# A change to a kernel

A Trainium2 kernel in Tile. Each change is traced through the code before it is run; then its result is given, and at the end why.

## The inputs

From the reference program:

~~~python
D_MODEL = 1024
BATCH = 1
SEQ = 2048
DEPTH = 1
GRID_W = 64
CTX_LEN = 256
N_MIXERS = 2
N_A_LAYERS = (DEPTH + N_MIXERS - 1) // N_MIXERS
N_B_LAYERS = DEPTH // N_MIXERS
EPS = 1e-6
HG_EXPAND = 128
HG_HEADS = D_MODEL // HG_EXPAND
HG_DK = HG_EXPAND
HG_DV = D_MODEL // HG_HEADS
HG_F = HG_HEADS * HG_DK
CHUNK = 64
D_RNN = D_MODEL
LRU_BLOCKS = 4
LRU_BW = D_RNN // LRU_BLOCKS
LRU_CONV_W = 4
LRU_C = 8.0
D_FF = 2816
FFN_CONV_W = 3
kernel_name = "hybrid_hgrn2_rglru_convffn_prefix_dit"
_drawn_inputs = setup_inputs
def setup_inputs(seed: int = 0) -> dict:
    key = jax.random.key(seed)
    ks = iter(jax.random.split(key, 32))
    nrm = lambda shape, s: jax.random.normal(next(ks), shape, jnp.float32) * s
    D = D_MODEL
    a0 = jax.random.uniform(next(ks), (N_B_LAYERS, 2, D_RNN), jnp.float32, 0.9, 0.999)
    sig = a0 ** (1.0 / LRU_C)
    lam = jnp.log(sig) - jnp.log1p(-sig)
    return {
        "x": nrm((BATCH, SEQ, D), 1.0),
        "c": nrm((BATCH, D), 1.0),
        "ctx": nrm((BATCH, CTX_LEN, D), 1.0),
        "c_ctx": nrm((D,), 1.0),
        "w_ada": nrm((DEPTH, D, 6 * D), D ** -0.5),
        "b_ada": nrm((DEPTH, 6 * D), 0.02),
        "norm_g": 1.0 + nrm((DEPTH, 2, D), 0.02),
        "hg_w_in": nrm((N_A_LAYERS, D, 5 * D), D ** -0.5),
        "hg_lb_logits": nrm((N_A_LAYERS + 1, 2, HG_F), 0.1),
        "hg_gnorm": 1.0 + nrm((N_A_LAYERS, HG_DV), 0.02),
        "hg_w_out": nrm((N_A_LAYERS, D, D), D ** -0.5),
        "lru_w_in": nrm((N_B_LAYERS, D, 2 * D_RNN), D ** -0.5),
        "lru_conv_w": nrm((N_B_LAYERS, LRU_CONV_W, D_RNN), LRU_CONV_W ** -0.5),
        "lru_conv_b": nrm((N_B_LAYERS, D_RNN), 0.02),
        "lru_wa": nrm((N_B_LAYERS, 2, LRU_BLOCKS, LRU_BW, LRU_BW), LRU_BW ** -0.5),
        "lru_ba": nrm((N_B_LAYERS, 2, D_RNN), 0.02),
        "lru_wx": nrm((N_B_LAYERS, 2, LRU_BLOCKS, LRU_BW, LRU_BW), LRU_BW ** -0.5),
        "lru_bx": nrm((N_B_LAYERS, 2, D_RNN), 0.02),
        "lru_lambda": lam,
        "lru_w_out": nrm((N_B_LAYERS, D_RNN, D), D_RNN ** -0.5),
        "ffn_w_up": nrm((DEPTH, D, 2 * D_FF), D ** -0.5),
        "ffn_conv_w": nrm((DEPTH, FFN_CONV_W, 2 * D_FF), FFN_CONV_W ** -0.5),
        "ffn_conv_b": nrm((DEPTH, 2 * D_FF), 0.02),
        "ffn_w_down": nrm((DEPTH, D_FF, D), D_FF ** -0.5),
        "final_g": 1.0 + nrm((D,), 0.02),
    }
def setup_inputs(seed=0):
    import zlib
    import numpy as np
    out = dict(_drawn_inputs(seed))
    spreads = {}
    factors = {'ctx': 8.0,
     'c_ctx': 6.804,
     'norm_g': 3.368,
     'hg_lb_logits': 8.0,
     'hg_gnorm': 4.748,
     'ffn_conv_b': 5.261,
     'final_g': 2.82}
    for name, (base, spread) in spreads.items():
        noise = np.random.default_rng([zlib.crc32(name.encode()), seed]).standard_normal(out[name].shape)
        drawn = base * np.exp(spread * noise) if base else spread * noise
        out[name] = __import__('jax').numpy.asarray(drawn.astype(out[name].dtype))
    for name, factor in factors.items():
        out[name] = (out[name] * factor).astype(out[name].dtype)
    return out
~~~

## The kernel

This version passes the check below. Parts that the changes do not touch are left out, as marked.

~~~python
import heapq
import numpy as np
from contextlib import ExitStack
import concourse.bass as bass
import concourse.tile as tile
import concourse.bacc as bacc
from concourse import mybir
from concourse.bass_utils import run_bass_kernel_spmd
F32 = mybir.dt.float32
F32R = mybir.dt.float32r
BF16 = mybir.dt.bfloat16
U32 = mybir.dt.uint32
AF = mybir.ActivationFunctionType
OP = mybir.AluOpType
AX = mybir.AxisListType
PSUM = bass.MemoryType.PSUM
DRAM = bass.MemoryType.DRAM
D = 1024
T = 2048
TC = 256
NH = 8
KT = 8
NT = T // 128
# ... lines 24 to 26 left out
HALF = T // 2
HT = NT // 2
# ... lines 29 to 32 left out
UT = 4
NS = 4 * UT
SEG = 33
def body(ctx, tc, a, out):
    nc = tc.nc
    pe, act, dve, pool, sp = nc.tensor, nc.scalar, nc.vector, nc.gpsimd, nc.sync
    cst = ctx.enter_context(tc.tile_pool(name="cst", bufs=1))
    dr = ctx.enter_context(tc.tile_pool(name="dr", bufs=1, space=DRAM))
    m_rows = [dr.tile([1, D], F32, name=f"m_row{i}") for i in range(4)]
    stash = [dr.tile([128, 4, NH, 128], F32, name=f"stash{i}") for i in range(NT)]
    lat_d = [dr.tile([128, D], F32, name=f"lat{i}") for i in range(NT)]
    vec = cst.tile([128, V_N], F32, name="vec")
    sp.dma_start(vec, a["vecs"])
    ident = cst.tile([128, 128], F32, name="ident")
    pool.memset(ident, 1.0)
    pool.affine_select(out=ident, in_=ident, pattern=[[-1, 128]], compare_op=OP.is_equal,
                       fill=0.0, base=0, channel_multiplier=1)
    def small(name, shape=(128, 8), dt=F32):
        return cst.tile(list(shape), dt, name=name)
    mhalf = small("mhalf")
    pool.memset(mhalf, -0.5)
    def rms_scale(dst, ss, n, width):
        dve.tensor_scalar(dst, ss, 1.0 / width, EPS, OP.mult, OP.add)
        pool.tensor_tensor(dst, dst, mhalf[:, 0:n], OP.pow)
    def split(h, l, src):
        act.activation(h, src, AF.Copy)
        dve.tensor_tensor(l, src, h.bitcast(F32), OP.subtract)
# ... lines 60 to 64 left out
    decb = small("decb", (128, NH, NT))
    def pool_(stack, name, bufs=1, **kw):
        return stack.enter_context(tc.tile_pool(name=name, bufs=bufs, reuse_waits="tile", **kw))
    def is_late(h, t):
        return h == NH - 1 and t == NT - 1
    def normalize(xt, junk, stp, on_act=False):
        ss = stp.tile([128, 1], F32, name="ss", tag="ss", bufs=2)
        rs = stp.tile([128, 1], F32, name="rs", tag="rs", bufs=2)
        act.activation(junk, xt, AF.Square, accum_out=ss)
        rms_scale(rs, ss, 1, D)
        if on_act:
            act.activation(xt, xt, AF.Copy, scale=rs)
        else:
            dve.tensor_scalar(xt, xt, rs, None, OP.mult)
    def transpose_mod(xt, hm, g, psp, A, B, tag, bufs, on_act):
        tp = psp.tile([128, 4, 128], F32, name="tp", tag=tag, bufs=bufs)
        for j in range(4):
            k = g * 4 + j
            pe.transpose(tp[:, j, :], xt[:, k * 128:(k + 1) * 128], ident)
        for j in range(4):
            k = g * 4 + j
            if on_act:
                act.activation(hm[:, k, :], tp[:, j, :], AF.Identity, bias=B[:, k:k + 1],
                               scale=A[:, k:k + 1])
            else:
                dve.tensor_scalar(hm[:, k, :], tp[:, j, :], A[:, k:k + 1], B[:, k:k + 1],
                                  OP.mult, OP.add)
    ch = ctx.enter_context(ExitStack())
    rawp = pool_(ch, "rawp", 2)
# ... lines 94 to 100 stand in the diff
    fix = pool_(c1, "fix")
    gp = pool_(c1, "gp", 2)
    xp = pool_(c1, "xp")
    def place(i, shape, dt, name):
        return hp.tile(shape, dt, name=name, tag=f"place{i}", bufs=1)
    TOK = [128, UT, 2, 4, 128]
    tok = {}
    tok_d = [[dr.tile(TOK, F32, name=f"tok{u}{kh}") for kh in range(2)] for u in range(2)]
    cxt = hq.tile([128, 2, 2, 2, 4, 128], F32R, name="cxt", tag="cxt", bufs=1)
# ... lines 110 to 113 left out
    def put_tok(hm, t, kh):
        src = hm[:, 4 * kh:4 * kh + 4]
        j = t % UT
        if t < 0:
            b = cxt[:, kh, t + 2]
            split(b[:, 0], b[:, 1], src)
        elif t < HT:
            b = block(t // UT, kh)[:, j]
            split(b[:, 0], b[:, 1], src)
        else:
            b = xp.tile([128, 2, 4, 128], F32R, name="stg", tag="stg", bufs=1)
            split(b[:, 0], b[:, 1], src)
            sp.dma_start(tok_d[t // UT - 2][kh][:, j], b.bitcast(F32))
    def x_tile(xt, t):
        src, r = (a["x"], t) if t >= 0 else (a["ctx"], t + 2)
        sp.dma_start(xt, src[r * 128:(r + 1) * 128])
    def load_w(h, ty):
        raw = rawp.tile([128, D], F32, name="raw", tag="raw")
        sp.dma_start(raw, a["w_in"][h, ty])
        w = wp.tile([128, 2, KT, 128], F32R, name="w", tag="w")
        split(w[:, 0], w[:, 1], raw.rearrange("p (k n) -> p k n", k=KT))
        return w
    def new_hm():
        return xp.tile([128, KT, 128], F32, name="hm", tag="hm", bufs=1)
    def load_x(xt, t, hm=None):
        x_tile(xt, t)
        junk = hm.rearrange("p k n -> p (k n)") if hm is not None else \
            xp.tile([128, D], F32, name="junk", tag="stg", bufs=1)
        normalize(xt, junk, gp, on_act=True)
    HEAD0 = (2, 1, 3, 0)
    staged = {}
    with ExitStack() as c0:
# ... lines 146 to 148 left out
        ada = [place(i, [128, 4, D], F32, "wada") for i in range(4)]
        def early_x(t):
            tag = ("ke", "ke", "kd", "qp", "qp", "qi", "qi")[t + 2]
            staged[t] = gp.tile([128, D], F32, name="x0", tag=tag, bufs=1 if tag == "kd" else 2)
            load_x(staged[t], t)
        act.activation(sil, vec[:, V_C:V_C + 16], AF.Sigmoid)
        dve.tensor_tensor(sil, sil, vec[:, V_C:V_C + 16], OP.mult)
        for k in range(KT):
            for i in range(2):
                n = 2 * k + i
                wt = ada[n // 4][:, n % 4]
                (sp if i else act).dma_start(
                    wt, a["w_ada"][k * 128:(k + 1) * 128, i * D:(i + 1) * D])
                for n in range(2):
                    pe.matmul(mps[2 * i + n], silv[:, k, :], wt[:, n * 512:(n + 1) * 512],
                              start=k == 0, stop=k == KT - 1)
# ... lines 165 to 167 left out
        m2 = [gp.tile([2, 512], F32, name="m2", tag="qg"[n // 2], bufs=2) for n in range(4)]
        for n in range(4):
            ada_done = act.activation(m2[n], mps[n], AF.Copy)
        mt = p0s.tile([128, 16, 2], F32, name="mt")
        for j in range(16):
            pe.transpose(mt[:, j, :], m2[j // 4][:, j % 4 * 128:(j % 4 + 1) * 128],
                         ident[0:2, 0:2])
        for i in (1, 0):
            dve.tensor_tensor(B1[i], mt[:, 0:8, i], vec[:, V_BA:V_BA + 8], OP.add)
            dve.tensor_tensor(A1[i], mt[:, 8:16, i], vec[:, V_BA + 8:V_BA + 16], OP.add)
            dve.scalar_tensor_tensor(A1[i], A1[i], 1.0, vec[:, V_NG:V_NG + 8], OP.add, OP.mult)
        hms = [new_hm(),
               xp.tile([128, KT, 128], F32, name="hm", tag="xt", bufs=1),
               gp.tile([128, KT, 128], F32, name="hm", tag="S", bufs=1)]
        for g in range(2):
            for j, hm in enumerate(hms):
                t = j - 2
                m = 0 if t >= 0 else 1
                transpose_mod(staged[t], hm, g, p0s, A1[m], B1[m], "tr", 3, (g + j) % 2)
# ... lines 187 to 192 left out
        lbw = gp.tile([128, 2, 128], F32, name="lbw", tag="so", bufs=2)
# ... lines 194 to 200 left out
        pool.tensor_tensor(e2f, eb, e2f, OP.pow)
        dve.tensor_tensor(mx, e2[:, 0], e2[:, 1], OP.add)
        dve.reciprocal(mx, mx)
        dve.tensor_tensor(lb, e2[:, 0], mx, OP.mult)
        dve.tensor_tensor(oml, e2[:, 1], mx, OP.mult)
    def gate_row(g, i, bias_col, p=rawp):
        sp.dma_start(g, m_rows[i].to_broadcast([128, D]))
        b = p.tile([128, D], F32, name="raw", tag="raw")
# ... lines 209 to 220 stand in the diff
            n = 128 // blk
            pool.affine_select(out=m, in_=m, pattern=[[-blk, n], [0, blk]],
                               compare_op=OP.is_ge, fill=0.0, base=0, channel_multiplier=1)
            pool.affine_select(out=m, in_=m, pattern=[[blk, n], [0, blk]],
                               compare_op=OP.is_ge, fill=0.0, base=blk - 1, channel_multiplier=-1)
        mf, mb = [fix.tile([128, 1, 128], F32, name=n) for n in ("mf", "mb")]
        for m, s in ((mf, 1), (mb, -1)):
            pool.memset(m, 1.0)
# ... lines 229 to 234 left out
        masks = [m.bitcast(U32).to_broadcast([128, UT, 128]) for m in (mb, mf)]
        scs = [ps.tile([128, UT, 128], F32, name=f"sc{d}", tag=f"sc{d}", bufs=1)
# ... lines 237 to 251 left out
        clock = [0]
        agenda = []
        def at(when, f):
            heapq.heappush(agenda, (when, len(asked), f))
            asked.append(when)
# ... lines 257 to 260 left out
        def tick():
            clock[0] += 1
            run(clock[0])
        def acc(z, w, rs):
            for k in range(KT):
                r = rs[k // 4]
# ... lines 267 to 269 left out
                pe.matmul(z, w[:, 1, k], h, start=False, stop=k == KT - 1, skip_group_check=True)
                tick()
        def project(w, u):
            n = 2 if u is None else UT
            z = ps.tile([128, n, 128], F32, name="z", tag="pj", bufs=3)
            acc(z, w, [cxt[:, kh] if u is None else tok[u, kh] for kh in range(2)])
            return z
        def make_tok(t, xt=None):
            got = [xt]
            hms = []
            def load():
                got[0] = xp.tile([128, D], F32, name="xt", tag="xt", bufs=1)
                hms.append(new_hm())
                load_x(got[0], t, hms[0])
            def put(g):
                if not hms:
                    hms.append(new_hm())
                transpose_mod(got[0], hms[0], g, ps, A1[0], B1[0], "tr", 1, g)
# ... lines 288 to 290 left out
        def gates(d, h, u, z):
            ns = 8 if u is None else NS
            F = Fs[1 if u is None else u][:, d, 0:ns, 1:SEG]
            zv = z.rearrange("p j (c t) -> p (j c) t", t=32)
            act.activation(F, zv[:, :, 31::-1] if d else zv, AF.Sigmoid)
            j = (1 - d) * NH + h
            act.activation(F, F, AF.Identity, bias=lb[:, j:j + 1], scale=oml[:, j:j + 1])
        def swish(z, tag):
            x = gp.tile([128, UT, 128], F32, name=tag, tag=tag, bufs=2)
            act.activation(x, z, AF.Sigmoid)
            dve.tensor_tensor(x, z, x, OP.mult)
            return x
        def factors(h, u, t0, q):
# ... lines 304 to 306 left out
            S = gp.tile([128, 2, NS, SEG], F32, name="S", tag="S", bufs=1)[:, :, 0:ns]
            flat = lambda x: x.rearrange("p c t -> p (c t)")
            for d in range(2):
                dve.tensor_tensor_scan(flat(S[:, d]), flat(F[:, d]), flat(d1[:, 0:ns]), 0.0,
                                       OP.mult, OP.max)
            def mid(name, shape=(2, NS, 32), bufs=2):
                return gp.tile([128, *shape], F32, name=name, tag=name, bufs=bufs)
# ... lines 314 to 322 left out
            pool.tensor_tensor(pre[:, :, :, 2], pre[:, :, :, 1], tot[:, :, :, 1], OP.mult)
            pool.tensor_tensor(pre[:, :, :, 3], pre[:, :, :, 2], tot[:, :, :, 2], OP.mult)
            pool.tensor_tensor(sd, pre[:, :, :, 3], tot[:, :, :, 3], OP.mult)
            pool.tensor_copy(suf[:, :, :, 2], tot[:, :, :, 3])
            pool.tensor_tensor(suf[:, :, :, 1], suf[:, :, :, 2], tot[:, :, :, 2], OP.mult)
            pool.tensor_tensor(suf[:, :, :, 0], suf[:, :, :, 1], tot[:, :, :, 1], OP.mult)
            TBf = TB.rearrange("p r s g -> p r (s g)")
            def scaled(dst, src, w):
                w = w[..., None].to_broadcast(list(w.shape) + [32])
                dve.tensor_tensor(dst, src, w, OP.mult)
# ... lines 333 to 336 left out
            pool.tensor_copy(decb[:, h, t0:t0 + nt], sd[:, 0])
# ... lines 338 to 341 left out
            for d in range(2):
                Fr = flat(F[:, d])[:, ::-1]
                dve.tensor_tensor_scan(Fr, Fr, flat(d1)[:, ::-1], 1.0, OP.mult, OP.max)
# ... lines 345 to 348 left out
            dve.tensor_tensor(qp[:, 0], qv, F[:, 0, :, 1:SEG], OP.mult)
            dve.tensor_tensor(qp[:, 1], qv, F[:, 1, :, 32:0:-1], OP.mult)
# ... lines 351 to 359 left out
            def halves(x, first):
                c = x[:, 0, first]
                step, inner = (32, [1, 32]) if len(x.shape) > 3 else (1, [0, 32])
                return bass.AP(tensor=c.tensor, offset=c.offset,
                               ap=[list(c.ap[0]), [(NS + 1 - 2 * first) * step, 2],
                                   [2 * step, NS // 2], inner])
            dve.tensor_tensor(halves(qp, 1), halves(qp, 1), halves(rt, 1), OP.mult)
            kd = mid("kd", bufs=1)
            scaled(kd, ke, TBf[:, 0:4:3])
            dve.tensor_tensor(halves(ke, 0), halves(ke, 0), halves(rt, 0), OP.mult)
            return kd, sd, ke, qp, qi, qm, km
        def turned(kd, s0, n):
            tr = ps.tile([128, n, 2, 128], F32, name="tr", tag="tr")
            for i in range(n):
                for d in range(2):
                    pe.transpose(tr[:, i, d], kd[:, d, 4 * (s0 + i):4 * (s0 + i) + 4], ident)
            kt = gp.tile([128, 2, 2, 128], F32, name="kt", tag="kt", bufs=2)
            act.activation(kt[:, 0:n], tr, AF.Copy)
            return kt
        def values(z, n):
            vt = gp.tile([128, UT, 128], F32, name="vt", tag="vt", bufs=1)
            act.activation(vt[:, 0:n], z, AF.Copy)
            v = gp.tile([128, UT, 128], F32, name="v", tag="v", bufs=2)
            def turn():
                tr = ps.tile([128, n, 128], F32, name="tr", tag="tr")
                for i in range(n):
                    pe.transpose(tr[:, i], vt[:, i], ident)
                act.activation(v[:, 0:n], tr, AF.Copy)
            return v, turn
        def context_state(h, kd, sd, v):
            kt = turned(kd, 0, 2)
            kv = ps.tile([128, 2, 2, 128], F32, name="kv", tag="kv")
            for s in range(2):
                for d in range(2):
                    pe.matmul(kv[:, d, s], kt[:, s, d], v[:, s], start=True, stop=True)
            kb = gp.tile([128, 2, 128], F32, name="kb", tag="sk", bufs=2)
            act.activation(kb, kv[:, 0], AF.Copy)
            dve.tensor_copy(Sf[:, h], kv[:, 1, 0])
            dve.scalar_tensor_tensor(Sf[:, h], Sf[:, h], sd[:, 1, 1:2], kv[:, 1, 1],
                                     OP.mult, OP.add)
            dve.scalar_tensor_tensor(Sb[:, h], kb[:, 1], sd[:, 0, 0:1], kb[:, 0],
                                     OP.mult, OP.add)
        def unit_steps(h, t0, made):
            kd, sd, ke, qp, qi, qm, km = made
            kts, states, vs = [], [], []
            at_ = gp.tile([128, UT, 128], F32, name="at", tag="at", bufs=2)
            q_ = act if h == NH - 1 and t0 == NT - UT else sp
            def scores():
# ... lines 408 to 410 left out
                kts.append(turned(kd, 0, 2))
                for s in range(UT):
                    for j in range(4):
                        qc = slice(2 - j // 2 * 2, 4 - j // 2 * 2)
                        score(0, s, km[:, s, j], j, qm[:, s, qc], qc)
                    for d in range(2):
                        for j in range(4):
                            qc = slice(j // 2 * 2, j // 2 * 2 + 2) if j % 2 == 1 - d \
                                else slice(j, j + 1)
                            score(d, s, ke[:, d, 4 * s + j], j,
                                  qp[:, d, 4 * s + qc.start:4 * s + qc.stop], qc)
                kts.append(turned(kd, 2, 2))
                for d in range(2):
                    dve.copy_predicated(ABs[d], masks[d], scs[d])
                dve.tensor_tensor(at_, *ABs, OP.add)
            def stepped(p):
                if p == 0:
                    states.append(gp.tile([128, UT - 1, 128], F32, name="states", tag="states",
                                          bufs=1))
                kt, v = kts[p], vs[0]
                st = [Sf[:, h]] + [states[0][:, i] for i in range(UT - 1)] + [Sf[:, h]]
                kv = ps.tile([128, 2, 2, 128], F32, name="kv", tag="kv")
                for d in (1, 0):
                    for i in range(2):
                        pe.matmul(kv[:, d, i], kt[:, i, d], v[:, 2 * p + i], start=True, stop=True)
                for i in range(2):
                    s = 2 * p + i
                    dve.scalar_tensor_tensor(st[s + 1], st[s], sd[:, 1, s:s + 1], kv[:, 1, i],
                                             OP.mult, OP.add)
                sk = gp.tile([128, 2, 128], F32, name="sk", tag="sk", bufs=2)
# ... lines 441 to 448 stand in the diff
                    s, t = 2 * p + i, t0 + 2 * p + i
                    q_.dma_start(stash[t][:, 0, h], sk[:, i])
                    sp.dma_start(stash[t][:, 1, h],
                                 qi[:, 0, 4 * s:4 * s + 4].rearrange("p g t -> p (g t)"))
            def outputs(p):
                v = vs[0]
                st = [Sf[:, h]] + [states[0][:, i] for i in range(UT - 1)]
                o = ps.tile([128, 2, 128], F32, name="o", tag="o")
                for i in range(2):
                    s = 2 * p + i
                    pe.matmul(o[:, i], qi[:, 1, 4 * s:4 * s + 4], st[s], start=True, stop=False)
                    pe.matmul(o[:, i], at_[:, s], v[:, s], start=False, stop=True)
                so = gp.tile([128, 2, 128], F32, name="so", tag="so", bufs=2)
# ... lines 462 to 468 stand in the diff
            def second():
                outputs(0)
                stepped(1)
            return scores, (vs.append, lambda: stepped(0), second, lambda: outputs(1))
# ... lines 473 to 479 stand in the diff
        spare = []
        def spare_raw():
            if not spare:
                spare.extend([hq.tile([128, 4, D], F32, name="spare", tag="cxt", bufs=1), 0])
            spare[1] += 1
            return spare[0][:, (spare[1] - 1) % 4]
        ones = small("ones", (128, 1))
        pool.memset(ones, 1.0)
        def ada_rest():
            for i in range(4):
                acc_ = xp.tile([128, D], F32, name="acc", tag="xt", bufs=1)
                c = (2 + i) * D
                for k in range(KT):
                    raw = spare_raw()
                    sp.dma_start(raw, a["w_ada"][k * 128:(k + 1) * 128, c:c + D])
                    if k == 0:
                        dve.tensor_scalar(acc_, raw, sil[:, k:k + 1], None, OP.mult)
                    else:
                        dve.scalar_tensor_tensor(acc_, raw, sil[:, k:k + 1], acc_, OP.mult, OP.add)
                    if k < KT - 1:
                        yield
                row = spare_raw()[0:1]
                for n in range(2):
                    z = ps.tile([1, 512], F32, name="z", tag="pj", bufs=3)
                    pe.matmul(z, ones, acc_[:, n * 512:(n + 1) * 512], start=True, stop=True)
                    act.activation(row[:, n * 512:(n + 1) * 512], z, AF.Copy)
                sp.dma_start(m_rows[i], row)
                yield
        g1s = []
        def gate1():
# ... lines 510 to 525 stand in the diff
            def weight(ty):
                if ty not in w:
                    w[ty] = load_w(h, ty)
                return w[ty]
            t0 = [HT * g, HT * g + UT]
            first = g == h == 0
            made, vs, qs = {}, {}, {}
            if g == 0:
                for d in range(2):
                    gates(d, h, None, project(weight(2 - d), None))
                ckd, csd = factors(h, None, None, None)
                cv, turn = values(project(weight(3), None), 2)
                at(clock[0] + 2, turn)
                at(clock[0] + 6, lambda: context_state(h, ckd, csd, cv))
            def gate(u):
                for d in range(2):
                    gates(d, h, u, project(weight(2 - d), u))
            def query(u, after):
                q = swish(project(weight(0), u), "q")
                scores, made[u] = unit_steps(h, t0[u], factors(h, u, t0[u], q))
                at(clock[0] + after, scores)
            def value(u, after):
                v, turn = values(project(weight(3), u), UT)
                made[u][0](v)
                at(clock[0] + 2, turn)
                if after:
                    finish(u, after)
            def finish(u, after):
                for f, dt in zip(made[u][1:], after):
                    at(clock[0] + dt, f)
            def out_gate(u):
                keep_gate(h, t0[u], swish(project(weight(4), u), "g"))
# ... lines 558 to 565 left out
                out_gate(0)
                out_gate(1)
                return
            gate(0)
            query(0, 16)
            gate(1)
            last = g == 1 and h == NH - 1
            query(1, 13 if last else 14)
# ... lines 574 to 584 stand in the diff
            out_gate(1)
        for t in range(1, 5):
            for i, f in enumerate(make_tok(t, staged[t])):
                at(2 + 4 * (t - 1) + 2 * i, f)
        for t in range(5, 8):
            for i, f in enumerate(make_tok(t)):
                at(20 + 10 * (t - 5) + 3 * i, f)
        for g in range(2):
            for h in range(NH):
                if g == 0 and 2 <= h < 6:
                    for n in range(2):
                        for i, f in enumerate(make_tok(HT + 2 * (h - 2) + n)):
                            at(clock[0] + 8 + 44 * n + 8 * i, f)
                if g == 1 and h == 0:
                    for u in range(2):
                        for kh in range(2):
                            del tok[u, kh]
                            sp.dma_start(block(u, kh).bitcast(F32), tok_d[u][kh])
                if g == 1 and h < NH - 1:
# ... lines 604 to 616 stand in the diff
    sh2, sc2 = small("sh2"), small("sc2")
    def mrow_T(i):
        return m_rows[i].rearrange("o (k p) -> p (o k)", p=128)
    sp.dma_start(sh2, mrow_T(1))
    sp.dma_start(sc2, mrow_T(2))
    dve.tensor_tensor(B2, sh2, vec[:, V_BA + 24:V_BA + 32], OP.add)
    dve.tensor_tensor(A2, sc2, vec[:, V_BA + 32:V_BA + 40], OP.add)
    dve.scalar_tensor_tensor(A2, A2, 1.0, vec[:, V_NG + 8:V_NG + 16], OP.add, OP.mult)
# ... lines 625 to 647 left out
    def split_w(p, src, tag, bufs):
        w = p.tile([128, 2, 4, 128], F32R, name="w", tag=tag, bufs=bufs)
        split(w[:, 0], w[:, 1], src)
# ... lines 651 to 653 left out
    PLACE_Q = {"T1": "ghl", "T2": "kq"}
    ghl2 = qp.tile([128, 2, 2, KT, 128], F32R, name="ghl", tag="ghl", bufs=1)
    ogs2 = qp.tile([128, 2, 2, NH, 128], F32, name="og", tag="og", bufs=1)
    kqs2 = qp.tile([128, 2, 2, NH, 128], F32, name="kq", tag="kq", bufs=1)
    raws = {}
    def raw_up(b):
        if not raws:
            raws["tile"] = qp.tile([128, 4, 2, 4, 128], F32, name="raw", tag="og", bufs=1)
# ... lines 662 to 664 left out
        sp.dma_start(r.rearrange("p i k n -> p (i k n)"), a["w_up"][b])
# ... lines 666 to 672 left out
    def load_rhs(half, n):
        if half == 0 or n not in EARLY:
            rhs[n] = rhs_tile(n)
            sp.dma_start(rhs[n].bitcast(F32), rhs_d[half][n])
    class Pair:
        def __init__(self, half, c):
            self.half, self.c, self.w = half, c, {}
        def load(self):
            self.raw = [raw_up(b) for b in (self.c, NFF + self.c)]
            self.src = {"A11": self.raw[0][:, 0], "A12": self.raw[0][:, 1]}
        def sums(self, eng, s1, s2):
            (a11, a12), (a21, a22) = [[r[:, i] for i in range(2)] for r in self.raw]
            eng.tensor_tensor(s1, a21, a22, OP.add)
            eng.tensor_tensor(s2, s1, a11, OP.subtract)
            self.src = {"A11": a11, "A12": a12, "A21": a21, "A22": a22, "S1": s1, "S2": s2}
        def sums_in_place(self):
# ... lines 689 to 691 left out
            act.activation(v["A11"], v["S1"], AF.Copy)
            self.src = {"S3": v["A21"], "S4": v["A12"], "S1": v["A11"], "A22": v["A22"]}
        def split(self, n, w=None):
            if n in self.w:
                return
            if n == "S3" and n not in self.src:
                s3 = self.src["A21"]
                pool.tensor_tensor(s3, self.src["A11"], s3, OP.subtract)
                self.src[n] = s3
            if n == "S4" and n not in self.src:
                s2 = self.src["S2"]
                pool.tensor_tensor(s2, self.src["A12"], s2, OP.subtract)
                self.src[n] = s2
            if w is None:
                w = wp.tile([128, 2, 4, 128], F32R, name="w", tag="w", bufs=RING)
            split(w[:, 0], w[:, 1], self.src[n])
            self.w[n] = w
    begun, behind = [], []
    first = [Pair(1, q) for q in range(2)]
    def mixer_out(c3):
        wn = pool_(c3, "wn", 2)
        wk = pool_(c3, "wk", 2)
# ... lines 714 to 779 stand in the diff
            rs = wn.tile([128, 1], F32, name="rs", tag="rs")
            act.activation(xn, lat, AF.Square, accum_out=ss)
            return (lambda: rms_scale(rs, ss, 1, D),
                    lambda: None,
                    lambda: dve.tensor_scalar(xn, lat, rs, None, OP.mult))
        odd, last_put = [], []
        def put(n, t, src):
            half, j = t // HT, t % HT // 2
            if half == 1 and n in EARLY:
                split(rhs[n][:, j, 0], rhs[n][:, j, 1], src)
                return
            if t:
                w = split_w(rawp, src, "raw", 2)
                (sp if t > 1 else act).dma_start(rhs_d[half][n][:, j], w.bitcast(F32))
                return
            w = last_put.pop(0)
            split(w[:, 0], w[:, 1], src)
            act.dma_start(rhs_d[half][n][:, j], w.bitcast(F32))
        def norm2(t, xn, on_act=True):
            hm = wn.tile([128, KT, 128], F32, name="hm", tag="hm", bufs=3)
            for g in range(2):
                transpose_mod(xn, hm, g, ps, A2, B2, "tr", 4, on_act)
            a, b = hm[:, 0:4], hm[:, 4:8]
            if t % 2:
# ... lines 804 to 807 left out
                odd.append(hm)
                return
            hm1 = odd.pop()
            a1, b1 = hm1[:, 0:4], hm1[:, 4:8]
            dve.tensor_tensor(a1, a1, a, OP.subtract)
            dve.tensor_tensor(b1, b1, a1, OP.subtract)
            put("B11", t, a)
            put("B21", t, b)
            put("T1", t, a1)
# ... lines 817 to 834 stand in the diff
            lat = wn.tile([128, D], F32, name="lat", tag="lat")
            sp.dma_start(lat, a["x"][t * 128:(t + 1) * 128])
            return lat
        def turn():
            gs.append(heads_T(t - 1))
            if t > 1:
                load_stash(3, 1, t - 2)
            if t > 2:
                load_stash(2, 1, t - 3)
        next_lat = load_lat(NT - 1)
        for t in range(NT - 1, -1, -1):
            lat = next_lat
            steps = ()
# ... lines 848 to 854 stand in the diff
                    f()
# ... lines 856 to 864 stand in the diff
                    p.load()
            if t == 0:
                for q, p in enumerate(first):
                    p.split("A11", hp.tile([128, 2, 4, 128], F32R, name="w", tag=("Sf", "Sb")[q],
# ... lines 869 to 874 stand in the diff
                norm2(t + 1, xn)
            sp.dma_start(lat_d[t], lat)
            prev = lat
        xn = wn.tile([128, D], F32, name="xn", tag="xn", bufs=1)
        steps = norm_steps(prev, xn)
        for f in steps:
            f()
        pl = [place(i, [128, 4, 2, 4, 128], F32R, "w") for i in range(3)]
        last_put.extend([pl[1][:, i] for i in (2, 3)] + [pl[2][:, i] for i in range(3)])
        for q, p in enumerate(first):
            p.split("A12", pl[0][:, q])
        for q, p in enumerate(first):
            p.sums(dve, *[pl[1][:, q, i].bitcast(F32) for i in range(2)])
        for q, p in enumerate(first):
            p.split("S2", pl[0][:, 2 + q])
        al = []
        for q, p in enumerate(first):
            z = ps.tile([128, HJ, 128], F32, name="z", tag="y")
            acc_mm(z, p.w.pop("A11"), rhs["B11"], True)
            u2 = h2p.tile([128, HJ, 128], F32, name="u2", tag="u2", bufs=2)
            act.activation(u2, z, AF.Copy)
            al.append((z, u2))
        for q, p in enumerate(first):
            z, u2 = al[q]
            acc_mm(z, p.w.pop("A12"), rhs["B21"], False)
            ug = u_tile(h2p, "g")
            act.activation(cols(ug, 0), z, AF.Copy)
            begun.append((u2, ug))
            if q == 0:
                behind.append(tc.cur_priority)
                norm2(0, xn)
        for q, p in enumerate(first):
            u2, _ = begun[q]
            z = ps.tile([128, HJ, 128], F32, name="z", tag="oi")
            acc_mm(z, p.w.pop("S2"), rhs["T2"], True)
            dve.tensor_tensor(u2, u2, z, OP.add)
# ... lines 911 to 914 left out
    wp = pool_(ctx, "wp")
    fa, fr, fp = [ctx.enter_context(ExitStack()) for _ in range(3)]
    rp = pool_(fr, "rp", side="right")
    wk = pool_(fa, "wka", 2)
    ps = pool_(fp, "psa", 2, space=PSUM)
    RING = NFF // 2
    LOOK = RING - 2
    bnd = wk.tile([128, 2 * NFF, 2], F32, name="bnd", bufs=1)
    class Middle:
        def __init__(self, pair, ug, uv):
            self.p, self.r = pair, {}
            half = pair.half
            self.n = slice(1, HALF) if half else slice(0, HALF + 1)
# ... lines 928 to 936 left out
        def tap(self, i, k):
# ... lines 938 to 940 left out
            if k == 1:
                self.edges(i)
                self.r[i] = wk.tile([128, UW], F32, name="r", tag=f"r{i}")
                act.activation(self.r[i][:, n], x, AF.Identity, scale=cw,
                               bias=conv[:, V_CB + b:V_CB + b + 1])
            else:
                r = self.r[i][:, n]
                dve.scalar_tensor_tensor(r, x, cw, r, OP.mult, OP.add)
                if i == 0 and k == 2:
                    act.activation(r, r, AF.Silu)
        def out(self):
            n = self.n
            g, v = self.r[0][:, n], self.r[1][:, n]
            dve.tensor_tensor(v, g, v, OP.mult)
# ... lines 955 to 958 left out
            sp.dma_start(m1[:, j0:j0 + HJ], vt[:, 1])
            if self.p.half:
                sp.dma_start(m0[:, j0, 1:], v[:, 1:128])
                sp.dma_start(m0[:, j0 + 1:j0 + HJ], vt[:, 0, 1:])
            else:
                sp.dma_start(m0[:, 0:HJ], vt[:, 0])
                sp.dma_start(m0[:, HJ, 0:1], v[:, HALF:HALF + 1])
# ... lines 966 to 980 left out
    def b_block(i, j, c, raw):
        r = (i * NC + c) * 128
        sp.dma_start(raw, a["w_down"][r:r + 128, j * 512:(j + 1) * 512])
        return raw
    def a_block(i, k, c, raw):
        sp.dma_start(raw, m_d[i][k][:, c].rearrange("p j n -> p (j n)"))
        return raw
    def right_split(s, src):
        w = wp.tile([128, 2, 512], F32R, name="wd", tag="w", bufs=RING)
        split(w[:, 0], w[:, 1], src)
# ... lines 991 to 999 left out
    def down_begin(i):
        if i == 2:
            for k in range(2):
                r = raw_down().rearrange("p (n c) -> p n c", n=2)
                first_raw.extend(b_block(0, 0, 2 * k + n, r[:, n]) for n in range(2))
        if i == 6:
            for c in range(2):
                first_raw.append(a_block(0, 0, c, raw_down()))
# ... lines 1008 to 1013 left out
        if 12 <= i:
            split(*lefts[i - 12], first_raw[i - 8])
# ... lines 1016 to 1019 left out
    for q, (u2, ug) in enumerate(begun):
        u2s[q], ugs[q] = u2, ug
    def prepare(g):
# ... lines 1023 to 1025 left out
        for p in pairs[:q + 1]:
            if id(p) not in loaded:
                loaded.add(id(p))
                p.load()
                p.sums(pool, *[wk.tile([128, 4, 128], F32, name=n, tag=n) for n in ("s1", "s2")])
        pairs[q].split(LEFT[n])
# ... lines 1032 to 1035 left out
    with tc.high_priority(offset=tc.cur_priority - behind[0]):
# ... lines 1037 to 1040 left out
    for g, (half, s, n, q, pairs) in enumerate(todo):
        prepare(g + LOOK)
        if pending:
            pending.pop(0)()
        w, r = pairs[q].w.pop(LEFT[n]), rhs[n]
        if n == "B11":
            z = bank["a", q] = ps.tile([128, HJ, 128], F32, name="za", tag="za")
            acc_mm(z, w, r, True)
            u2s[q] = h2p.tile([128, HJ, 128], F32, name="u2", tag="u2", bufs=2)
            act.activation(u2s[q], z, AF.Copy)
        elif n == "T2":
            z = ps.tile([128, HJ, 128], F32, name="zb", tag="zb")
# ... lines 1053 to 1087 left out
    ps = pool_(fb, "psb", 8, space=PSUM)
# ... lines 1089 to 1096 left out
    ST = [128, HT, 512]
    P = h2p.tile(ST, F32, name="P", tag="rB22", bufs=1)
    X = mk.tile(ST, F32, name="X")
    st = {}
    def left_raw():
        return wk.tile([128, HALF], F32, name="lr", tag="lr", bufs=4)
# ... lines 1103 to 1132 left out
    def load_right(s):
# ... lines 1134 to 1139 left out
        raw = []
# ... lines 1141 to 1167 left out
    def residual2(t, dh, v):
        cs = slice(dh * 512, (dh + 1) * 512)
        lat = wk.tile([128, 512], F32, name="latd", tag="latd", bufs=3)
# ... lines 1171 to 1175 left out
        act.activation(sq, v, AF.Square, accum_out=sums[:, dh, t:t + 1])
    def finish(t, vs):
        ss = wk.tile([128, 1], F32, name="ssf", tag="ssf", bufs=2)
        rs = wk.tile([128, 1], F32, name="rsf", tag="rsf", bufs=2)
# ... lines 1180 to 1232 left out
    S = V = None
    for s in range(N):
        ph, c = divmod(s, NC)
        if s == 4:
# ... lines 1237 to 1239 left out
            wk = pool_(fb, "wkb")
            S = wk.tile([128, NC, HT, 128], F32, name="S")
# ... lines 1242 to 1310 left out
~~~

## The check

Each version is built for the chip and then run in the instruction-level simulator with its race detector on. The run must end, and the outputs must be finite and agree with the reference within bounds. A version can fail by a data race, a semaphore race, a deadlock, NaN or inf, wrong values, a read of memory that it has not written, or a refusal by the build. The simulator fills memory that was never written with NaN and refuses most reads of bytes that still belong to an earlier tile. Tile gives a tile its slot at its first write; tiles of one tag take their slots in the order in which the code first writes them, while other ready work may be reordered; a deadlock over slots is found when the kernel is built.

## Change 1, to the kernel above

~~~diff
--- before.py
+++ after.py
@@ -94,7 +94,6 @@
     hp = pool_(ch, "hp")
     Sf = hp.tile([128, NH, 128], F32, name="Sf", tag="Sf", bufs=1)
     Sb = hp.tile([128, NH, 128], F32, name="Sb", tag="Sb", bufs=1)
-    late = Sf[:, 0:4]
     c1 = ctx.enter_context(ExitStack())
     wp = pool_(c1, "wp", 4)
     hq = pool_(c1, "hq")
@@ -209,12 +208,48 @@
         sp.dma_start(b, a["b_ada"][:, bias_col:bias_col + D].to_broadcast([128, D]))
         dve.tensor_tensor(g, g, b, OP.add)
     wos = {}
-    marks = []
     def w_out_part(v, k):
         i = 2 * (k // 4) + (v == "l")
         if i not in wos:
             wos[i] = place(i, [128, 4, D], F32R, "wo")
         return wos[i][:, k % 4]
+    q4s = [slice(q4 * 4, (q4 + 1) * 4) for q4 in range(2)]
+    def heads_core(kq, o_, t, oi_tile, small_tile, between=()):
+        between = list(between)
+        ss, rs = small_tile("ss8"), small_tile("rs8")
+        ois = []
+        for hs in q4s:
+            oi = oi_tile()
+            for j in range(4):
+                h = hs.start + j
+                pe.matmul(oi[:, j], kq[:, 1, h], Sb[:, h], start=True, stop=True)
+            ois.append(oi)
+        for hs, oi in zip(q4s, ois):
+            o = o_[:, hs]
+            dve.tensor_tensor(o, o, oi, OP.add)
+            if between:
+                between.pop(0)()
+            act.activation(oi, o, AF.Square)
+        for h in range(NH):
+            dve.scalar_tensor_tensor(Sb[:, h], Sb[:, h], decb[:, h, t:t + 1],
+                                     kq[:, 0, h], OP.mult, OP.add)
+        for hs, oi in zip(q4s, ois):
+            dve.tensor_reduce(ss[:, hs], oi, AX.X, OP.add)
+        if between:
+            between.pop(0)()
+        rms_scale(rs, ss, NH, 128)
+        o = o_[:, 0:4]
+        dve.tensor_tensor(o, o, rs[:, 0:4, None].to_broadcast([128, 4, 128]), OP.mult)
+        for h in range(4, NH):
+            act.activation(o_[:, h], o_[:, h], AF.Copy, scale=rs[:, h:h + 1])
+    def heads_turn(o_, g_, gh, gl, tp_tile):
+        for hs in q4s:
+            tp = tp_tile()
+            for j in range(4):
+                pe.transpose(tp[:, j], o_[:, hs.start + j], ident)
+            dve.tensor_tensor(tp, tp, g_[:, hs], OP.mult)
+            split(gh[:, hs], gl[:, hs], tp)
+    first_out = []
     def mixer_scan():
         ps = pool_(c1, "ps", space=PSUM)
         def in_block(m, blk):
@@ -441,8 +476,8 @@
                 n = 2
                 if is_late(h, t0 + 2 * p + 1):
                     n = 1
-                    act.activation(late[:, 0], kv[:, 0, 1], AF.Copy)
-                    pool.tensor_copy(late[:, 1],
+                    act.activation(tops[0][:, 0, h], kv[:, 0, 1], AF.Copy)
+                    pool.tensor_copy(tops[0][:, 1, h],
                                      qi[:, 0, 4 * UT - 4:].rearrange("p g t -> p (g t)"))
                 act.activation(sk[:, 0:n], kv[:, 0, 0:n], AF.Copy)
                 for i in range(n):
@@ -462,7 +497,7 @@
                 n = 2
                 if is_late(h, t0 + 2 * p + 1):
                     n = 1
-                    act.activation(late[:, 2], o[:, 1], AF.Copy)
+                    act.activation(tops[0][:, 2, h], o[:, 1], AF.Copy)
                 act.activation(so[:, 0:n], o[:, 0:n], AF.Copy)
                 for i in range(n):
                     q_.dma_start(stash[t0 + 2 * p + i][:, 2, h], so[:, i])
@@ -473,7 +508,7 @@
         def keep_gate(h, t0, g):
             for i in range(UT):
                 if is_late(h, t0 + i):
-                    pool.tensor_copy(late[:, 3], g[:, i])
+                    pool.tensor_copy(tops[0][:, 3, h], g[:, i])
                 else:
                     (act if h == NH - 1 and t0 >= HT else sp).dma_start(
                         stash[t0 + i][:, 3, h], g[:, i])
@@ -510,16 +545,33 @@
             g1 = xp.tile([128, D], F32, name="g1", tag="xt", bufs=1)
             gate_row(g1, 0, 2 * D)
             g1s.append(g1)
-        wraw = {}
+        wraw, tops = {}, []
         def out_weight(k):
             if k < 4:
                 raw = rawp.tile([128, D], F32, name="raw", tag="raw")
             else:
-                raw = wraw[k] = spare_raw()
+                if k % 2 == 0:
+                    wraw[k, k + 1] = wp.tile([128, 2, D], F32, name="wraw", tag="w")
+                raw = wraw[k // 2 * 2, k // 2 * 2 + 1][:, k % 2]
             sp.dma_start(raw, a["w_out"][k * 128:(k + 1) * 128, :])
             dve.scalar_tensor_tensor(raw, raw, vec[:, V_GN:V_GN + 1], g1s[0], OP.mult, OP.mult)
             if k < 4:
                 split(w_out_part("h", k), w_out_part("l", k), raw)
+        def load_top():
+            tops.append(hq.tile([128, 4, NH, 128], F32, name="top", tag="cxt", bufs=1))
+            sp.dma_start(tops[0][:, :, 0:NH - 1], stash[NT - 1][:, :, 0:NH - 1])
+        banks = ["sc0", "sc1"]
+        def last_heads():
+            heads_core(tops[0], tops[0][:, 2], NT - 1,
+                       lambda: ps.tile([128, 4, 128], F32, name="oi", tag=banks.pop(0), bufs=1),
+                       lambda n: gp.tile([128, NH], F32, name=n, tag=n, bufs=1))
+        def last_turn():
+            gh = hp.tile([128, KT, 128], F32R, name="gh", tag="Sf", bufs=1)
+            gl = rawp.tile([128, KT, 128], F32R, name="gl", tag="raw")
+            first_out.append((gh, gl))
+            banks.extend(["kv", "tr"])
+            heads_turn(tops[0][:, 2], tops[0][:, 3], gh, gl,
+                       lambda: ps.tile([128, 4, 128], F32, name="tp", tag=banks.pop(0), bufs=1))
         rest = ada_rest()
         def head(g, h):
             w = head0 if g == h == 0 else {}
@@ -574,11 +626,11 @@
             value(0, (4, 7, 10) if last else (5, 9, 13))
             if last:
                 value(1, (3, 5, 7))
-                marks.append(tc.cur_priority)
+                at(clock[0] + 9, last_heads)
                 out_gate(0)
-                marks.append(tc.cur_priority)
-                for k in range(4):
-                    at(clock[0] + 2 * k, lambda k=k: out_weight(k))
+                weight(4)
+                for n, k in enumerate((4, 5, 6, 7, 0, 1, 2, 3)):
+                    at(clock[0] + n, lambda k=k: out_weight(k))
             else:
                 out_gate(0)
                 value(1, (5, 9, 13))
@@ -604,13 +656,13 @@
                     for i in range(5):
                         at(clock[0] + 4 + 16 * i, lambda: next(rest, None))
                 if g == 1 and h == NH - 1:
+                    at(clock[0] + 12, load_top)
                     at(clock[0] + 4, gate1)
-                    for k in range(4, KT):
-                        at(clock[0] + 4 * k, lambda k=k: out_weight(k))
                 head(g, h)
         run(1 << 30)
+        last_turn()
         for k in range(4, KT):
-            split(w_out_part("h", k), w_out_part("l", k), wraw[k])
+            split(w_out_part("h", k), w_out_part("l", k), wraw[k // 2 * 2, k // 2 * 2 + 1][:, k % 2])
     mixer_scan()
     c1.close()
     A2, B2 = small("A2"), small("B2")
@@ -714,66 +766,31 @@
         ps = pool_(c3, "ps2", 2, space=PSUM)
         def load_stash(i, n, t):
             v = kqs2[:, t % 2] if i == 0 else ogs2[:, i - 2:i - 2 + n, t % 2]
-            w = NH - 1 if is_late(NH - 1, t) else NH
-            if w < NH:
-                act.activation(v[:, :, w], late[:, i:i + n], AF.Copy)
-            sp.dma_start(v[:, :, 0:w], stash[t][:, i:i + n, 0:w])
+            sp.dma_start(v, stash[t][:, i:i + n])
         def outs(t):
             return ogs2[:, 0, t % 2]
         def gates(t):
             return ogs2[:, 1, t % 2]
         def heads(t, between=()):
-            if 0 < t < NT - 1:
+            if t:
                 load_stash(0, 2, t - 1)
             kq, o_ = kqs2[:, t % 2], outs(t)
-            between = list(between)
-            ss = wk.tile([128, NH], F32, name="ss8", tag="ss8")
-            rs = wk.tile([128, NH], F32, name="rs8", tag="rs8")
-            q4s = [slice(q4 * 4, (q4 + 1) * 4) for q4 in range(2)]
-            ois = []
-            for hs in q4s:
-                oi = ps.tile([128, 4, 128], F32, name="oi", tag="oi")
-                for j in range(4):
-                    h = hs.start + j
-                    pe.matmul(oi[:, j], kq[:, 1, h], Sb[:, h], start=True, stop=True)
-                ois.append(oi)
-            for hs, oi in zip(q4s, ois):
-                o = o_[:, hs]
-                dve.tensor_tensor(o, o, oi, OP.add)
-                if between:
-                    between.pop(0)()
-                act.activation(oi, o, AF.Square)
-            for h in range(NH):
-                dve.scalar_tensor_tensor(Sb[:, h], Sb[:, h], decb[:, h, t:t + 1],
-                                         kq[:, 0, h], OP.mult, OP.add)
-            for hs, oi in zip(q4s, ois):
-                dve.tensor_reduce(ss[:, hs], oi, AX.X, OP.add)
-            if between:
-                between.pop(0)()
-            rms_scale(rs, ss, NH, 128)
-            o = o_[:, 0:4]
-            dve.tensor_tensor(o, o, rs[:, 0:4, None].to_broadcast([128, 4, 128]), OP.mult)
-            for h in range(4, NH):
-                act.activation(o_[:, h], o_[:, h], AF.Copy, scale=rs[:, h:h + 1])
+            heads_core(kq, o_, t, lambda: ps.tile([128, 4, 128], F32, name="oi", tag="oi"),
+                       lambda n: wk.tile([128, NH], F32, name=n, tag=n), between)
         def heads_T(t):
             gh, gl = [ghl2[:, t % 2, i] for i in range(2)]
-            for q4 in range(2):
-                hs = slice(q4 * 4, (q4 + 1) * 4)
-                tp = ps.tile([128, 4, 128], F32, name="tp", tag="tr", bufs=4)
-                for j in range(4):
-                    pe.transpose(tp[:, j], outs(t)[:, q4 * 4 + j], ident)
-                dve.tensor_tensor(tp, tp, gates(t)[:, hs], OP.mult)
-                split(gh[:, hs], gl[:, hs], tp)
+            heads_turn(outs(t), gates(t), gh, gl,
+                       lambda: ps.tile([128, 4, 128], F32, name="tp", tag="tr", bufs=4))
             return gh, gl
-        def residual(n, lat, gh, gl, between=None):
+        def residual(n, lat, gh, gl, between={}):
             cs = slice(n * 512, (n + 1) * 512)
             y = ps.tile([128, 512], F32, name="y", tag="y")
             for k in range(KT):
                 pe.matmul(y, gh[:, k], w_out_part("h", k)[:, cs], start=k == 0, stop=False)
                 pe.matmul(y, gh[:, k], w_out_part("l", k)[:, cs], start=False, stop=False)
                 pe.matmul(y, gl[:, k], w_out_part("h", k)[:, cs], start=False, stop=k == KT - 1)
-                if k == 1 and between:
-                    between()
+                if k in between:
+                    between[k]()
             dve.tensor_tensor(lat[:, cs], lat[:, cs], y, OP.add)
         def norm_steps(lat, xn):
             ss = wn.tile([128, 1], F32, name="ss", tag="ss")
@@ -817,18 +834,10 @@
             put("T2", t, b1)
             dve.tensor_tensor(b, b, b1, OP.subtract)
             put("T4", t, b)
-        with tc.high_priority(offset=tc.cur_priority - marks[0]):
-            load_stash(0, 2, NT - 1)
-            load_stash(2, 1, NT - 1)
-        with tc.high_priority(offset=tc.cur_priority - marks[1]):
-            heads(NT - 1)
         load_stash(0, 2, NT - 2)
-        load_stash(3, 1, NT - 1)
-        load_stash(2, 1, NT - 2)
-        gs = [heads_T(NT - 1)]
-        heads(NT - 2)
-        load_stash(3, 1, NT - 2)
+        load_stash(2, 2, NT - 2)
         load_stash(2, 1, NT - 3)
+        gs = [first_out[0]]
         sp.dma_start(conv[:, 0:V_CN], a["conv"])
         prev = None
         def load_lat(t):
@@ -848,7 +857,7 @@
             if prev is not None:
                 xn = wn.tile([128, D], F32, name="xn", tag="xn", bufs=1)
                 steps = norm_steps(prev, xn)
-            if t > 1:
+            if 1 < t < NT - 1:
                 heads(t - 2, steps)
             else:
                 for f in steps:
@@ -856,9 +865,11 @@
             if t:
                 next_lat = load_lat(t - 1)
             g = gs.pop(0)
-            residual(0, lat, *g, between=turn if 0 < t < NT - 1 else None)
             if t == NT - 1:
-                turn()
+                residual(0, lat, *g, between={3: lambda: heads(t - 1)})
+                heads(t - 2)
+            else:
+                residual(0, lat, *g, between={1: turn} if t else {})
             if t == 1:
                 load_rhs(1, "T2")
                 for p in first:
@@ -869,6 +880,8 @@
                                            bufs=1))
                 norm2(1, xn)
             residual(1, lat, *g)
+            if t == NT - 1:
+                turn()
             if t == 0:
                 load_rhs(1, "T1")
             if prev is not None and t:
~~~

### Trace

1. Hunks, in order.
 - `late = Sf[:, 0:4]` goes.
 - `marks` goes. `heads_core` and `heads_turn` become shared functions, and `first_out` is new.
 - `stepped`, `outputs` and `keep_gate` write the late slices to `tops[0][:, 0..3, h]`.
 - `out_weight` for k >= 4 uses `wp` tag "w" instead of the spare. `load_top` (hq "cxt"), `last_heads` (PSUM "sc0", "sc1"; gp "ss8", "rs8") and `last_turn` (hp "Sf", rawp "raw", PSUM "kv", "tr") are new.
 - The last head's agenda changes, and `last_turn()` runs after `run(1 << 30)`.
 - In `mixer_out`, `load_stash`, `heads`, `heads_T` and `residual` are simplified, the prologue shrinks, and the t = 15 iteration is reordered.

2. Slot "cxt". `top` is 4·8·128·4 = 16384 bytes. `cxt` is 2·2·2·4·128·4 = 16384, and `spare` is the same. Is the spare still in use when `load_top` is traced? `ada_rest` yields 8 times per i, 32 in all, while heads 0..6 of g = 1 schedule 35 calls of `next`. At 10 projections of 8 ticks a head lasts about 80 ticks, so head 6's last call at +68 falls inside it. `out_weight` no longer calls `spare_raw`. The spare's last accessor precedes the new tile, and the slot has no cycle.

3. Does `load_top` read parts of stash[15] before they are written? In head 6, with c the clock after value(1)'s projection, `stepped(0)` is due at c+5, `second` at c+9 and `outputs(1)` at c+13. `out_gate(1)` ends at c+8 and stores index 3. Head 7 starts there, so `load_top` is due at c+20. All four indices of heads 0..6 are traced before it, and Tile makes the DRAM dependency a wait. Column 7 of stash[15] is never written, and the DMA reads only `0:NH - 1`. Closed.

4. Late writes. `is_late` holds for h = 7, t0 = 12, p = 1, i = 1. Index 0 gets `kv[:, 0, 1]`, index 1 gets `qi`, index 2 gets `o[:, 1]` and index 3 gets `g[:, 3]`. These match the stash's order. `tops[0]` exists from head 7's tick 12, while gate(0) still runs to tick 16. The Pool copies read and write SBUF only; the PSUM sources go through `act`, which respects the Trainium skill's PSUM page (GpSimd cannot touch PSUM). The DMA covers columns 0..6 and these writes cover column 7, so the tile is complete.

5. Agenda of the last head. Let q be the clock after query(1)'s projection.
 - Scores for u = 1 are due at q+13. value(0) ends at q+8, and its finishes fall at q+12, q+15 and q+18.
 - value(1) ends at q+16, and its finishes fall at q+19, q+21 and q+23.
 - `last_heads` is due at q+25, and `out_gate(0)` ends at q+24, so it runs on the first tick of `out_gate(1)`.
 Does `last_heads` see all of indices 0, 1 and 2? Indices 0 and 1 for column 7 come at q+21 and index 2 at q+23. `decb[:, h, 15]` for h = 7 was written in `factors` before q+13. `Sb` was last written by `context_state` in g = 0. Only index 3 is still missing, and `heads_core` does not read it. `last_turn`, after the whole run, does.

6. PSUM. Tags pj (3), sc0, sc1, tr, kv and o make 8 banks. The two `oi` tiles are [128, 4, 128] fp32, 2 KiB, the size of `scs`. The last read of `scs` is in the scores at q+13, before q+25, so the slots can be handed over. `banks` holds two entries and `heads_core` pops two; `last_turn` appends "kv" and "tr" and `heads_turn` pops two. The previous kv user is `stepped(1)` at q+21, and the last tr user is an earlier turn. Each `oi` matmul is a whole group, start and stop, in its own columns. By the Trainium skill's PSUM page a start clears bits rather than data, so earlier columns survive.

7. Slots of `wp`, 4 of 8 KiB. The `wraw` tile is 2·1024·4 = 8 KiB. It is first written by the DMA of out_weight(4), due q+24, run at q+25. By then types 2, 1, 0 and 3 have been used for the last time, and only type 4 is live. Could the two `wraw` tiles block type 4? `weight(4)` was loaded inside `out_gate(0)`, ahead of them. Keys: k = 4 stores under (4, 5) and k = 5 reads `wraw[4, 5]`; k = 6, 7 likewise. With n = 0..7 they fire in that order, the last at q+31, inside `out_gate(1)`, which ends at q+32. `g1s[0]` exists since tick 4. Closed.

8. `w_out_part` for k < 4 takes places 0 and 1, for k >= 4 places 2 and 3. `block` is left out, so the place of each token block is not visible. If the u = 0 blocks hold 0 and 1, their last reader is `out_gate(0)`, traced before out_weight(0). The splits for k >= 4 stay after the run. The order relative to the token readers is not weakened.

9. `gh` takes tag "Sf": 8·128·4 = 4 KiB, equal to `Sf`. The last printed access to `Sf` is `st[4]` in `stepped(1)` at q+21; removing `late` removes its later readers. `gl` takes one 4 KiB raw slot. Both pools lie under `ch`, so `c1.close()` does not free them. `tops`, `wraw` and `g1` do lie under `c1`, but their last readers come before the close. Does `gl` starve `put`? The first `put` comes with norm2(15) in iteration t = 14, after residual(1) of t = 15 is traced. The later "Sf" tile for `A11` comes at t = 0. No cycle.

10. Iterations of `mixer_out`. The prologue loads kq 14 into slot 0, outs and gates 14 via `load_stash(2, 2, 14)` into `ogs2[:, 0:2, 0]` (shape [128, 2, 8, 128] on both sides), and outs 13 into slot 1.
 - t = 15: residual(0) calls heads(14) at k = 3, which first loads kq 13 into slot 1. heads(13) then loads kq 12 into slot 0, after heads(14)'s reads in trace order. Then residual(1), then `turn`: heads_T(14), gates 13 into slot 1, outs 12 into slot 0 after the transposes read outs 14.
 - t = 14: heads(12) has outs 12 and kq 12. `turn` at k = 1 does heads_T(13), whose gates have arrived.
 - t = 1: no heads; turn gives heads_T(0). t = 0: `{}`, no turn.
 Is the list `gs` in step? It starts as `[first_out[0]]`. t = 15 pops it before `turn` appends 14, and t = 14 pops 14 and appends 13. It is in step. The `Sb` recurrence runs 15, 14, 13, ... in trace order.

11. heads(14) inside an open `y` group: `oi` (2), `y` (2) and `tr` (4) fill 8 banks, and `oi` sits in banks other than `y`, so its starts do not clear y's bits. PE waits on the kq DMA and on `Sb`; neither depends on the later y matmuls. There is no hang here.

12. New operands. `rms_scale` with n = 8 fits `mhalf` (128, 8). `heads_turn` multiplies PSUM by SBUF, one PSUM input, as VectorE requires; all PSUM writes are fp32. The two gp tags add 32 bytes each before padding, too little to sum. No printed line still names `late` or `marks`.

13. Weighing. Nothing found leads to a failure. The riskiest new access is the read of `tops[0]` column 7 in `last_heads`. It is closed by `value(1, (3, 5, 7))` against `at(clock[0] + 9, last_heads)`: the producers are traced at +5 and +7. What remains is space in the left-out lines and an unseen user of a reused tag. The forecast is a pass.

Verdict before the run: it passes the check (chance of passing: 86 in 100).

### Result

The version passed the check.

## Why change 1 passed

A near version produced NaN or inf:

~~~text
NonfiniteError: stash15_79 has 49152 nan elements, 10.714285714285714%
~~~

From that version to this one:

~~~diff
--- before.py
+++ after.py
@@ -657,5 +657,5 @@
                         at(clock[0] + 4 + 16 * i, lambda: next(rest, None))
                 if g == 1 and h == NH - 1:
-                    load_top()
+                    at(clock[0] + 12, load_top)
                     at(clock[0] + 4, gate1)
                 head(g, h)
~~~

The easiest place to break is `load_top`, which copies `stash[NT - 1][:, :, 0:NH - 1]` from DRAM. Tile tracks dependencies from accesses in the order in which the code makes them. A read traced before its writer therefore gets no wait for that writer and fetches bytes not yet written.

Let c be the clock after head 6's `value(1, (5, 9, 13))` projection. `second`, which calls `stepped(1)`, is due at c+9 and stores indices 0 and 1 of tile 15. `outputs(1)` is due at c+13 and stores index 2. `out_gate(1)` ends at c+8 and has stored index 3, and head 7 begins there. The line `at(clock[0] + 12, load_top)` places the read at c+20, seven ticks after the last writer.

The near version calls `load_top()` at c+8. The message fits exactly: 49152 is 3·128·128, three missing blocks, indices 0, 1 and 2 of head 6. The total, 49152 / 0.10714, is 458752 = 128·4·7·128, the shape of that DMA's source. The deciding rule comes from the Tile description of access history, and the message confirms it. `run` is left out, but the pass and the count agree with it firing items when due. A run on a chip: not run.

The trace in hindsight. The forecast was right. Step 3 decided it: it placed `second`, which calls `stepped(1)`, at c+9, `outputs(1)` at c+13 and `load_top` at c+20, the distance that the near version removes. Step 13 instead ranked column 7 in `last_heads` as riskiest, although the near run failed in the load of columns 0 to 6, at column 6. Step 8 rested on the left-out `block`. Step 9's "first `put` comes with norm2(15)" rested on left-out lines: for odd t the printed part shows only `odd.append(hm)` and a return. The space doubt and the slot doubts over "cxt", "w", "Sf" and "raw" are settled for the build and the simulator.

To carry over. When a DMA that gathers a DRAM buffer is placed on an agenda with deferred writers, list the due tick of every writer left over from the previous loop trip and check that the read is traced after the last one.
